# A change to a kernel

A Trainium2 kernel in raw Bass for eight cores. Each change is traced through the code before it is run; then its result is given, and at the end why.

## The inputs

From the reference program:

~~~python
D_MODEL = 1024
BATCH = 4
SEQ = 4096
DEPTH = 1
CHUNK = 64
Q_BLOCK = 128
HEAD_DIM = 64
ROPE_THETA = 10000.0
EPS = 1e-6
N_DIFF_HEADS = 4
DIFF_V_DIM = 2 * HEAD_DIM
DIFF_QK = N_DIFF_HEADS * 2 * HEAD_DIM
DIFF_V = N_DIFF_HEADS * DIFF_V_DIM
N_FOX_HEADS = 8
FOX_W = N_FOX_HEADS * HEAD_DIM
MIX_W = DIFF_V + FOX_W
PROJ_WIDTHS = (DIFF_QK, DIFF_QK, DIFF_V, FOX_W, FOX_W, FOX_W, N_FOX_HEADS)
D_IN = sum(PROJ_WIDTHS)
N_GROUPS = 4
EXPERTS_PER_GROUP = 4
N_EXPERTS = N_GROUPS * EXPERTS_PER_GROUP
TOP_K_IN_GROUP = 2
D_EXPERT = D_MODEL // 2
def setup_inputs(seed: int = 0) -> dict:
    key = jax.random.key(seed)
    ks = jax.random.split(key, 20)
    f32 = jnp.float32
    nrm = lambda k, shape, s: jax.random.normal(k, shape, f32) * s
    gain = lambda k, shape: 1.0 + 0.02 * jax.random.normal(k, shape, f32)
    return {
        "x": jax.random.normal(ks[0], (BATCH, SEQ, D_MODEL), f32),
        "norm_attn_g": gain(ks[1], (DEPTH, D_MODEL)),
        "w_in": nrm(ks[2], (DEPTH, D_MODEL, D_IN), D_MODEL ** -0.5),
        "b_forget": jax.random.uniform(ks[3], (DEPTH, N_FOX_HEADS), f32, 1.0, 4.0),
        "lambda_q1": nrm(ks[4], (DEPTH, HEAD_DIM), 0.1),
        "lambda_k1": nrm(ks[5], (DEPTH, HEAD_DIM), 0.1),
        "lambda_q2": nrm(ks[6], (DEPTH, HEAD_DIM), 0.1),
        "lambda_k2": nrm(ks[7], (DEPTH, HEAD_DIM), 0.1),
        "diff_norm_g": gain(ks[8], (DEPTH, DIFF_V_DIM)),
        "w_out": nrm(ks[9], (DEPTH, MIX_W, D_MODEL), MIX_W ** -0.5),
        "norm_ffn_g": gain(ks[10], (DEPTH, D_MODEL)),
        "router_group_w": nrm(ks[11], (DEPTH, D_MODEL, N_GROUPS), D_MODEL ** -0.5),
        "router_group_b": nrm(ks[12], (DEPTH, N_GROUPS), 0.01),
        "router_expert_w": nrm(ks[13], (DEPTH, D_MODEL, N_EXPERTS), D_MODEL ** -0.5),
        "router_expert_b": nrm(ks[14], (DEPTH, N_EXPERTS), 0.01),
        "w_gate": nrm(ks[15], (DEPTH, N_EXPERTS, D_MODEL, D_EXPERT), D_MODEL ** -0.5),
        "w_up": nrm(ks[16], (DEPTH, N_EXPERTS, D_MODEL, D_EXPERT), D_MODEL ** -0.5),
        "w_down": nrm(ks[17], (DEPTH, N_EXPERTS, D_EXPERT, D_MODEL), D_EXPERT ** -0.5),
        "norm_final_g": gain(ks[18], (D_MODEL,)),
    }
~~~

## The kernel

This version passes the check below. Parts that the changes do not touch are left out, as marked.

~~~python
import numpy as np
import ml_dtypes
from contextlib import ExitStack
import concourse.bass as bass
import concourse.mybir as mybir
from concourse.bass_utils import run_bass_kernel_spmd
F32 = mybir.dt.float32
BF16 = mybir.dt.bfloat16
I32 = mybir.dt.int32
AF = mybir.ActivationFunctionType
ALU = mybir.AluOpType
AX = mybir.AxisListType
EPS = 1e-6
LAM_INIT = 0.8 - 0.6 * 1.0
NEXP = 16
CAP = 512
NSLOT = NEXP * CAP
# ... lines 18 to 46 left out
def build():
# ... lines 48 to 52 left out
    w_in = din("w_in", [1024, 3080])
# ... lines 54 to 75 left out
    wg_d = din("wg", [16, 1024, 512])
    wu_d = din("wu", [16, 1024, 512])
    wd_d = din("wd", [16, 512, 1024])
# ... lines 79 to 84 left out
    with ExitStack() as es:
        uniq = [0]
        def sb(sc, name, shape, dt):
            uniq[0] += 1
            return sc.enter_context(nc.sbuf_tensor("s%d_%s" % (uniq[0], name), list(shape), dt))
        def sem(sc, name):
            uniq[0] += 1
            return sc.enter_context(nc.semaphore("m%d_%s" % (uniq[0], name)))
# ... lines 93 to 107 left out
        def w_cols(ap):
            return ap.rearrange("(c p) n -> p c n", p=128)
# ... lines 110 to 187 left out
        with ExitStack() as pa:
# ... lines 189 to 197 left out
            with ExitStack() as sw:
# ... lines 199 to 229 left out
                with nc.Block() as block:
# ... lines 231 to 247 left out
                    def _(e):
# ... lines 249 to 252 left out
                        for blk in range(NBLK):
                            if blk + 2 < NBLK:
                                sweep_act(e, t, blk + 2)
                            if blk < 8:
                                for tt in range(4):
                                    n = blk * 4 + tt
                                    e.wait_ge(v_done, n + 1)
                                    e.activation(out=Vd[:, n, :, 0:128],
                                                 in_=banks[6 + tt % 2][:].rearrange("p (h d) -> p h d", h=4),
                                                 func=AF.Copy).then_inc(v_kept, 1)
                    @block.vector
                    def _(e):
# ... lines 265 to 281 left out
                        for blk in range(NBLK):
                            if blk + 2 < NBLK:
                                sweep_dve(e, t, blk + 2, hT_free)
                            b2 = blk % 2
                            e.wait_ge(trig_in[b2], 32 * (blk // 2 + 1))
                            for h in range(4):
# ... lines 288 to 292 left out
                                e.tensor_tensor(out=t1[k % 2][:], in0=banks[ba][:], in1=ct[b2][:], op=ALU.mult).then_inc(turned_by, 1)
                                e.wait_ge(projected, 2 * k + 2)
                                e.tensor_tensor(out=t2[k % 2][:], in0=banks[bb][:], in1=sn[b2][:], op=ALU.mult).then_inc(turned_by, 1)
                    @block.gpsimd
                    def _(e):
                        e.dma_start(out=wA[:], in_=w_cols(w_in[:, 512:1024])).then_inc(wA_in, 16)
                        e.dma_start(out=wB[:], in_=w_cols(wks_d)).then_inc(wB_in, 16)
                        e.dma_start(out=wC[:], in_=w_cols(w_in[:, 1024:1536])).then_inc(wC_in, 16)
                        for blk in range(NBLK):
                            if blk == 8:
                                e.wait_ge(projected, 64)
                                e.dma_start(out=wA[:], in_=w_cols(w_in[:, 0:512])).then_inc(wA_in, 16)
                                e.dma_start(out=wB[:], in_=w_cols(wqs_d)).then_inc(wB_in, 16)
# ... lines 306 to 527 left out
        with ExitStack() as pb:
# ... lines 529 to 541 left out
            with ExitStack() as sw:
# ... lines 543 to 565 left out
                with nc.Block() as block:
# ... lines 567 to 576 left out
                    def _(e):
                        e.dma_start(out=wA[:], in_=w_cols(w_in[:, 2048:2560])).then_inc(wA_in, 16)
                        e.dma_start(out=wB[:], in_=w_cols(w_in[:, 2560:3072])).then_inc(wB_in, 16)
                        e.dma_start(out=wF[:], in_=w_cols(w_in[:, 3072:3080])).then_inc(wF_in, 16)
                        e.wait_ge(projected, 32)
                        e.dma_start(out=wA[:], in_=w_cols(w_in[:, 1536:2048])).then_inc(wA_in, 16)
                    @block.scalar
                    def _(e):
                        sweep_act(e, t, 0)
                        sweep_act(e, t, 1)
                        for blk in range(NBLK):
                            if blk + 2 < NBLK:
                                sweep_act(e, t, blk + 2)
                            for hp in range(4):
# ... lines 591 to 594 left out
                                e.activation(out=dst, in_=banks[2 + k % 3][:], func=AF.Copy,
# ... lines 596 to 832 left out
        with ExitStack() as pc:
# ... lines 834 to 841 left out
            with ExitStack() as c1:
# ... lines 843 to 903 left out
                with nc.Block() as block:
                    @block.sync
                    def _(e):
                        e.dma_start(out=rw32[:], in_=w_cols(rw_d)).then_inc(const_in, 16)
# ... lines 908 to 918 left out
                    def _(e):
# ... lines 920 to 926 left out
                        for tk in range(16):
                            for k in range(2):
# ... lines 929 to 933 left out
                                e.activation(out=hmT32[tk % 2][:, 4 * k:4 * k + 4, :], in_=banks[bk][:].rearrange("p (c t) -> p c t", c=4),
                                             func=AF.Copy).then_inc(hm_kept, 1)
# ... lines 936 to 940 left out
                    def _(e):
                        e.dma_start(out=wo[:], in_=w_cols(w_out)).then_inc(wo_in, 16)
# ... lines 943 to 1002 left out
                        e.wait_ge(rt_step, 10)
                        e.scalar_tensor_tensor(out=EL2[:], in0=oh1[:], scalar=-1e30, in1=EL[:], op0=ALU.mult, op1=ALU.add).then_inc(rt_step, 1)
                        e.wait_ge(rt_step, 11)
                        e.tensor_reduce(out=m2[:], in_=EL2[:], axis=AX.X, op=ALU.max).then_inc(rt_step, 1)
                        e.wait_ge(rt_step, 12)
                        e.tensor_tensor(out=oh2[:], in0=EL2[:], in1=bc3(m2, 16), op=ALU.is_equal).then_inc(rt_step, 1)
                        e.wait_ge(rt_step, 13)
                        e.tensor_tensor(out=dd[:], in0=m2[:], in1=m1[:], op=ALU.subtract).then_inc(rt_step, 1)
                        e.wait_ge(rt_exp, 2)
                        e.tensor_scalar(out=w1[:], in0=dd[:], scalar1=1.0, scalar2=None, op0=ALU.add).then_inc(rt_step, 1)
                        e.wait_ge(rt_step, 15)
                        e.reciprocal(out=w1[:], in_=w1[:]).then_inc(rt_step, 1)
                        e.wait_ge(rt_step, 16)
                        e.tensor_tensor(out=w1[:], in0=w1[:], in1=gw[:], op=ALU.mult).then_inc(rt_step, 1)
                        e.wait_ge(rt_step, 17)
                        e.tensor_tensor(out=w2[:], in0=dd[:], in1=w1[:], op=ALU.mult).then_inc(rt_step, 1)
                        e.tensor_copy(out=w12[:, 0, :], in_=w1[:]).then_inc(rt_step, 1)
                        e.tensor_tensor(out=Mb[:], in0=oh1[:], in1=oh2[:], op=ALU.add).then_inc(rt_step, 1)
                        e.wait_ge(rt_step, 18)
                        e.tensor_copy(out=w12[:, 1, :], in_=w2[:]).then_inc(rt_step, 1)
                        e.wait_ge(ranked, 2)
                        e.tensor_reduce(out=cmax[:], in_=banks[1][:, 0:16], axis=AX.X, op=ALU.max).then_inc(rt_step, 1)
                        e.wait_ge(rt_step, 22)
                        e.tensor_scalar(out=cmax[:], in0=cmax[:], scalar1=OVF_AT, scalar2=None, op0=ALU.is_gt).then_inc(rt_step, 1)
                        e.wait_ge(rt_step, 23)
                        e.tensor_copy(out=ovf[:], in_=cmax[:]).then_inc(rt_step, 1)
                        rank = banks[0][:, 0:256].rearrange("p (a b) -> p a b", a=16)
                        e.tensor_tensor(out=slotf[:], in0=rank, in1=ebase[:], op=ALU.add).then_inc(rt_step, 1)
                        e.wait_ge(rt_step, 25)
                        e.tensor_tensor(out=okf[:], in0=slotf[:], in1=ebase[:], op=ALU.subtract).then_inc(rt_step, 1)
                        e.wait_ge(rt_step, 26)
                        e.tensor_scalar(out=okf[:], in0=okf[:], scalar1=float(CAP), scalar2=1.0e6, op0=ALU.is_ge, op1=ALU.mult).then_inc(rt_step, 1)
                        e.wait_ge(rt_step, 27)
                        e.tensor_tensor(out=slotf[:], in0=slotf[:], in1=okf[:], op=ALU.add).then_inc(rt_step, 1)
                        e.wait_ge(rt_step, 28)
                        e.tensor_tensor(out=okf[:], in0=slotf[:], in1=oh1[:], op=ALU.mult).then_inc(rt_step, 1)
                        e.wait_ge(rt_step, 29)
                        e.tensor_reduce(out=posf[:, 0, :], in_=okf[:], axis=AX.X, op=ALU.add).then_inc(rt_step, 1)
                        e.wait_ge(rt_step, 30)
                        e.tensor_tensor(out=okf[:], in0=slotf[:], in1=oh2[:], op=ALU.mult).then_inc(rt_step, 1)
                        e.wait_ge(rt_step, 31)
                        e.tensor_reduce(out=posf[:, 1, :], in_=okf[:], axis=AX.X, op=ALU.add).then_inc(rt_step, 1)
                        e.wait_ge(rt_step, 32)
                        e.tensor_copy(out=pos[:], in_=posf[:]).then_inc(pos_ok, 1)
                        e.tensor_tensor(out=oh1[:], in0=oh1[:], in1=bc3(w1, 16), op=ALU.mult).then_inc(rt_step, 1)
                        e.tensor_tensor(out=oh2[:], in0=oh2[:], in1=bc3(w2, 16), op=ALU.mult).then_inc(rt_step, 1)
                        e.wait_ge(rt_step, 34)
                        e.tensor_tensor(out=comb[:], in0=oh1[:], in1=oh2[:], op=ALU.add)
                    @block.tensor
                    def _(e):
                        e.wait_ge(wo_in, 16)
                        for tk in range(16):
                            for hf in range(2):
                                if tk >= 1:
                                    e.wait_ge(x2_ok, 2 * tk - 1 + hf)
                                mm_group(e, banks[hf][:], [(OT[:, c, tk * 128:(tk + 1) * 128], wo[:, c, hf * 512:(hf + 1) * 512]) for c in range(8)]
                                         ).then_inc(out_done, 1)
                        e.wait_ge(const_in, 16 * 7)
                        for tk in range(16):
                            e.wait_ge(hm_ok, tk + 1)
                            for k in range(2):
                                bk = 2 + 2 * (tk % 2) + k
                                if tk >= 2:
                                    e.wait_ge(hm_kept, 2 * (tk - 2) + k + 1)
                                for c in range(4 * k, 4 * k + 4):
                                    last = e.transpose(out=banks[bk][:, (c % 4) * 128:(c % 4 + 1) * 128],
                                                       in_=hm32[tk % 2][:, c * 128:(c + 1) * 128], identity=identf[:])
                                last.then_inc(hm_turned, 1)
                            e.wait_ge(hm_kept, 2 * tk + 2)
                            if tk >= 2:
                                e.wait_ge(logit_ok, tk - 1)
                            mm_group(e, banks[6 + tk % 2][:, 0:20], [(hmT32[tk % 2][:, c, :], rw32[:, c, :]) for c in range(8)]
                                     ).then_inc(routed, 1)
                        e.wait_ge(rt_step, STEP_MB)
                        for tk in range(16):
                            last = mm_group(e, banks[0][:, tk * 16:(tk + 1) * 16],
                                            [(onesb[:], Mb[:, tp, :]) for tp in range(tk)] + [(ustrict[:], Mb[:, tk, :])])
                        last.then_inc(ranked, 1)
                        mm_group(e, banks[1][:, 0:16], [(onesb[:], Mb[:, tp, :]) for tp in range(16)]).then_inc(ranked, 1)
            with ExitStack() as c2:
# ... lines 1083 to 1089 stand in the diff
                xgT = [sb(c2, "xgT%d" % i, [128, 8, CAP], BF16) for i in range(2)]
                ysb = [sb(c2, "ysb%d" % i, [128, 1024], F32) for i in range(2)]
                ygl = []
                for wb in wgb + wub + wdb:
# ... lines 1094 to 1140 stand in the diff
                    if gq >= 2:
                        e.wait_ge(s["silued"], gq - 1)
                    mm_group(e, banks[bg][:], [(wgb[b2][:, c, ft * 128:(ft + 1) * 128], rhs_of(c)) for c in range(8)]).then_inc(s["gated"], 1)
                    if gq >= 2:
                        e.wait_ge(s["acted"], gq - 1)
                    mm_group(e, banks[bu][:], [(wub[b2][:, c, ft * 128:(ft + 1) * 128], rhs_of(c)) for c in range(8)]).then_inc(s["gated"], 1)
                def act_silu(e, s, gq):
                    e.wait_ge(s["gated"], 2 * gq + 1)
                    if gq >= 2:
                        e.wait_ge(s["acted"], gq - 1)
                    e.activation(out=sg[gq % 2][:], in_=banks[0 if gq % 2 == 0 else 2][:], func=AF.Silu).then_inc(s["silued"], 1)
                def dve_gate(e, s, b2, ft, gq):
                    e.wait_ge(s["silued"], gq + 1)
                    e.wait_ge(s["gated"], 2 * gq + 2)
                    e.tensor_tensor(out=aT[b2][:, ft, :], in0=sg[gq % 2][:], in1=banks[1 if gq % 2 == 0 else 3][:],
                                    op=ALU.mult).then_inc(s["acted"], 1)
                sp = sems_moe("s_")
                xg_in = [sem(c2, "xg_in%d" % i) for i in range(4)]
                xg_turned = sem(c2, "xg_turned")
                xgT_ok = sem(c2, "xgT_ok")
                ys_out = [sem(c2, "ys_out%d" % i) for i in range(2)]
                yg_in = [sem(c2, "yg_in%d" % i) for i in range(NY)]
                yg_used = sem(c2, "yg_used")
# ... lines 1164 to 1172 stand in the diff
                            if q >= 4:
                                e.wait_ge(xg_turned, q - 3)
                            e.dma_start(out=xg[q % 4][:], in_=xs_d[q * 128:(q + 1) * 128, :]).then_inc(xg_in[q % 4], 16)
                    fetch(0)
                    for ex in range(NEXP):
                        if ex + 1 < NEXP:
                            fetch(ex + 1)
                        for j in range(NJ):
                            y = ex * NJ + j
# ... lines 1182 to 1187 stand in the diff
                    e.wait_ge(sp["downed"], 8 * NEXP)
                    for i in range(32):
                        if i >= NY:
                            e.wait_ge(yg_used, 2 * (i - NY + 1))
                        e.indirect_dma_start(out=ygl[i % NY], out_offset=None, in_=ys_d[:, :],
# ... lines 1193 to 1212 stand in the diff
                            q = ex * NJ + j
                            e.wait_ge(xg_turned, q + 1)
                            if ex >= 2:
                                e.wait_ge(sp["gated"], 8 * (ex - 1))
# ... lines 1217 to 1230 stand in the diff
                            y = ex * NJ + j
                            e.wait_ge(sp["downed"], 2 * y + 1)
# ... lines 1233 to 1240 stand in the diff
                        if i % 2 == 1:
                            e.wait_ge(yg_used, 2 * i)
                        for hf in range(2):
                            e.scalar_tensor_tensor(out=x2[:, tk, hf * 512:(hf + 1) * 512], in0=ygl[i % NY][:, hf * 512:(hf + 1) * 512],
                                                   scalar=w12[:, i % 2, tk:tk + 1], in1=x2[:, tk, hf * 512:(hf + 1) * 512],
                                                   op0=ALU.mult, op1=ALU.add).then_inc(yg_used, 1)
                def sparse_pe(e):
                    def turn(ex):
                        for j in range(NJ):
                            q = ex * NJ + j
                            e.wait_ge(xg_in[q % 4], 16 * (q // 4 + 1))
                            if q >= 2:
                                e.wait_ge(xgT_ok, q - 1)
                            pTv = banks[6 + q % 2][:].bitcast(BF16)
                            for c in range(8):
                                last = e.transpose(out=pTv[:, c * 128:(c + 1) * 128], in_=xg[q % 4][:, c * 128:(c + 1) * 128], identity=identb[:])
                            last.then_inc(xg_turned, 1)
                    turn(0)
# ... lines 1259 to 1273 stand in the diff
                                if y >= 1:
# ... lines 1275 to 1293 stand in the diff
                                gq = (ex * 4 + tb) * 4 + ft
                                if tb >= 1 or ex >= 2:
                                    e.wait_ge(de["downed"], 8 * ((ex * 4 + tb) if tb else (ex - 1) * 4))
                                dve_gate(e, de, ex % 2, ft, gq)
                            for tt in range(4):
                                tk = tb * 4 + tt
                                for hf in range(2):
                                    y = ((ex * 4 + tb) * 4 + tt) * 2 + hf
                                    e.wait_ge(de["downed"], y + 1)
                                    if ex >= 1:
                                        e.wait_ge(y_added, y - 31)
# ... lines 1305 to 1319 stand in the diff
                            for tt in range(4):
                                for hf in range(2):
                                    y = ((ex * 4 + tb) * 4 + tt) * 2 + hf
                                    if y >= 4:
                                        e.wait_ge(y_added, y - 3)
                                    mm_group(e, banks[4 + y % 4][:], [(aT[b2][:, ft, tt * 128:(tt + 1) * 128], wdb[b2][:, ft, hf * 512:(hf + 1) * 512])
                                                                      for ft in range(4)]).then_inc(de["downed"], 1)
                with nc.Block() as block:
                    @block.sync
                    def _(e):
                        e.reg_load(br_sp, ovf[0:1, 0:1])
                        with e.If_eq(br_sp, 0):
# ... lines 1332 to 1338 stand in the diff
                        e.reg_load(br_act, ovf[0:1, 0:1])
                        with e.If_eq(br_act, 0):
                            sparse_act(e)
                            e.nop()
                        with e.Else():
                            dense_act(e)
                            e.nop()
                    @block.vector
                    def _(e):
                        e.reg_load(br_dve, ovf[0:1, 0:1])
                        with e.If_eq(br_dve, 0):
                            sparse_dve(e)
                            e.nop()
                        with e.Else():
                            dense_dve(e)
                            e.nop()
                    @block.gpsimd
                    def _(e):
                        e.reg_load(br_pool, ovf[0:1, 0:1])
                        with e.If_eq(br_pool, 0):
# ... lines 1359 to 1364 stand in the diff
                        e.reg_load(br_pe, ovf[0:1, 0:1])
                        with e.If_eq(br_pe, 0):
                            sparse_pe(e)
                            e.nop()
                        with e.Else():
                            dense_pe(e)
                            e.nop()
            with ExitStack() as c3:
                gbn = sb(c3, "gbn", [128, 1024], F32)
                ob = [sb(c3, "ob%d" % i, [128, 1024], F32) for i in range(2)]
                g_in = sem(c3, "g_in")
                squared = sem(c3, "squared")
                rooted = sem(c3, "rooted")
                rs_ok = sem(c3, "rs_ok")
                ob_ok = sem(c3, "ob_ok")
                stored = [sem(c3, "stored%d" % i) for i in range(2)]
                with nc.Block() as block:
                    @block.sync
                    def _(e):
                        e.dma_start(out=gbn[:], in_=g_fin.broadcast_to([128, 1024])).then_inc(g_in, 16)
                        for tk in range(16):
                            e.wait_ge(ob_ok, tk + 1)
                            e.dma_start(out=out[tk * 128:(tk + 1) * 128, :], in_=ob[tk % 2][:]).then_inc(stored[tk % 2], 16)
                        e.wait_ge(stored[0], 16 * 8)
                        e.wait_ge(stored[1], 16 * 8)
                    @block.scalar
                    def _(e):
                        for tk in range(16):
                            if tk >= 1:
                                e.wait_ge(squared, tk)
                            e.activation(out=junk[:], in_=x2[:, tk, :], func=AF.Square, accum_out=ssc[:, tk:tk + 1]).then_inc(squared, 1)
                        e.wait_ge(squared, 16)
                        e.activation(out=ssc[:], in_=ssc[:], func=AF.Sqrt, scale=1.0 / 1024, bias=EPS).then_inc(rooted, 1)
                    @block.vector
                    def _(e):
                        e.wait_ge(rooted, 1)
                        e.reciprocal(out=ssc[:], in_=ssc[:]).then_inc(rs_ok, 1)
                        e.wait_ge(rs_ok, 1)
                        e.wait_ge(g_in, 16)
                        for tk in range(16):
                            if tk >= 2:
                                e.wait_ge(stored[tk % 2], 16 * (tk // 2))
                            e.scalar_tensor_tensor(out=ob[tk % 2][:], in0=x2[:, tk, :], scalar=ssc[:, tk:tk + 1], in1=gbn[:],
                                                   op0=ALU.mult, op1=ALU.mult).then_inc(ob_ok, 1)
    return nc
def _const_tables():
    f32 = np.float32
    inv_freq = (f32(1.0) / (f32(10000.0) ** (np.arange(0, 64, 2, dtype=f32) / f32(64)))).astype(f32)
    pos = np.arange(4096, dtype=f32)
    ang = (pos[:, None] * inv_freq[None, :]).astype(f32)
    cos = np.cos(ang).astype(f32)
    sin = np.sin(ang).astype(f32)
    r = np.arange(128)
    dh = r % 64
    cosT = cos[:, dh % 32].T.copy()
    sgn = np.where(dh < 32, -1.0, 1.0).astype(f32)
    sinT = (sin[:, dh % 32].T * sgn[:, None]).astype(f32)
    return cosT, sinT
def _masks(hf):
    k = np.arange(128)[:, None, None]
    r = np.arange(4)[None, :, None]
    q = np.arange(256)[None, None, :]
    md = np.zeros((128, 2, 4, 256), np.float32)
    mf = np.zeros((128, 2, 4, 256), np.float32)
    for par in range(2):
        if par == 0:
            kb = r
            j = 0 if hf == 0 else 1
        else:
            kb = 4 + r
            j = 3 if hf == 0 else 2
        s = kb * 128 + k
        t = j * 256 + q
        mf[:, par] = np.where(s <= t, 3e38, 0.0)
        md[:, par] = np.where((s // 64) <= (t // 64), 3e38, 0.0)
    return (md.reshape(128, 2, 1024).astype(ml_dtypes.bfloat16),
            mf.reshape(128, 2, 1024).astype(ml_dtypes.bfloat16))
def own_tokens(hf):
    return np.concatenate([np.arange(j * 256, (j + 1) * 256) for j in own_qtiles(hf)])
def prep(inputs):
    f32 = np.float32
    x = np.asarray(inputs["x"], f32)
    w_in = np.ascontiguousarray(np.asarray(inputs["w_in"], f32)[0])
# ... lines 1448 to 1450 left out
    common = {
        "w_in": w_in,
        "wqs": swap_cols(w_in[:, 0:512]),
        "wks": swap_cols(w_in[:, 512:1024]),
# ... lines 1455 to 1505 left out
~~~

## The check

Each version is built for the chip and then run in the instruction-level simulator with its race detector on. The run must end, and the outputs must be finite and agree with the reference within bounds. A version can fail by a data race, a semaphore race, a deadlock, NaN or inf, wrong values, a read of memory that it has not written, or a refusal by the build. The simulator fills memory that was never written with NaN and refuses most reads of bytes that still belong to an earlier tile.

## Change 1, to the kernel above

~~~diff
--- before.py
+++ after.py
@@ -1083,7 +1083,6 @@
                 wgb = [sb(c2, "wgb%d" % i, [128, 8, 512], BF16) for i in range(2)]
                 wub = [sb(c2, "wub%d" % i, [128, 8, 512], BF16) for i in range(2)]
                 wdb = [sb(c2, "wdb%d" % i, [128, 4, 1024], BF16) for i in range(2)]
-                stg = [sb(c2, "stg%d" % i, [128, 1024], F32) for i in range(3)]
                 aT = [sb(c2, "aT%d" % i, [128, 4, 512], BF16) for i in range(2)]
                 sg = [sb(c2, "sg%d" % i, [128, 512], F32) for i in range(2)]
                 xg = [sb(c2, "xg%d" % i, [128, 1024], BF16) for i in range(4)]
@@ -1094,47 +1093,17 @@
                     v = wb[:].rearrange("p a b -> p (a b)").bitcast(F32)
                     ygl += [v[:, 0:1024], v[:, 1024:2048]]
                 NY = len(ygl)
-                def piece_src(ex, k):
-                    if k < 8:
-                        w = wg_d if k < 4 else wu_d
-                        return w[ex, (k % 4) * 256:(k % 4 + 1) * 256, :].rearrange("(c p) n -> p c n", p=128)
-                    return wd_d[ex, (k - 8) * 128:(k - 7) * 128, :]
-                def piece_stage(ex, k):
-                    s = stg[(ex * 12 + k) % 3][:]
-                    return s.rearrange("p (c n) -> p c n", c=2) if k < 8 else s
-                def piece_dst(ex, k):
-                    if k < 8:
-                        w = wgb if k < 4 else wub
-                        return w[ex % 2][:, 2 * (k % 4):2 * (k % 4) + 2, :]
-                    return wdb[ex % 2][:, k - 8, :]
-                CAST_AT = {"ft0": (0, 1), "ft1": (2,), "ft2": (3, 4), "ft3": (5,), "j0": (6, 7), "j1": (8,), "j2": (9, 10, 11), "j3": ()}
-                ALL12 = tuple(range(12))
                 def sems_moe(pfx):
-                    s = {n: sem(c2, pfx + n) for n in ("cast_v", "cast_a", "gated", "silued", "acted", "downed", "y_v", "y_a")}
-                    s["w_in"] = [sem(c2, pfx + "w_in%d" % i) for i in range(3)]
-                    return s
-                def sp_weights(e, s, ex):
-                    for k in ALL12:
-                        q = ex * 12 + k
-                        if q >= 3:
-                            e.wait_ge(s["cast_v"] if (q - 3) % 2 == 0 else s["cast_a"], (q - 3) // 2 + 1)
-                        e.dma_start(out=piece_stage(ex, k), in_=piece_src(ex, k)).then_inc(s["w_in"][q % 3], 16)
-                def cast_v(e, s, ex, ks, gu_each, dn_each):
-                    for k in ks:
-                        if k % 2 == 0:
-                            q = ex * 12 + k
-                            e.wait_ge(s["w_in"][q % 3], 16 * (q // 3 + 1))
-                            if ex >= 2:
-                                e.wait_ge(s["gated"] if k < 8 else s["downed"], (gu_each if k < 8 else dn_each) * (ex - 1))
-                            e.tensor_copy(out=piece_dst(ex, k), in_=piece_stage(ex, k)).then_inc(s["cast_v"], 1)
-                def cast_a(e, s, ex, ks, gu_each, dn_each):
-                    for k in ks:
-                        if k % 2 == 1:
-                            q = ex * 12 + k
-                            e.wait_ge(s["w_in"][q % 3], 16 * (q // 3 + 1))
-                            if ex >= 2:
-                                e.wait_ge(s["gated"] if k < 8 else s["downed"], (gu_each if k < 8 else dn_each) * (ex - 1))
-                            e.activation(out=piece_dst(ex, k), in_=piece_stage(ex, k), func=AF.Copy).then_inc(s["cast_a"], 1)
+                    return {n: sem(c2, pfx + n) for n in ("wg_in", "wu_in", "wd_in", "gated", "silued", "acted", "downed", "y_v", "y_a")}
+                def pool_weights(e, s, ex, gu_each, dn_each):
+                    b2 = ex % 2
+                    if ex >= 2:
+                        e.wait_ge(s["gated"], gu_each * (ex - 1))
+                    e.dma_start(out=wgb[b2][:], in_=w_cols(wg_d[ex])).then_inc(s["wg_in"], 16)
+                    e.dma_start(out=wub[b2][:], in_=w_cols(wu_d[ex])).then_inc(s["wu_in"], 16)
+                    if ex >= 2:
+                        e.wait_ge(s["downed"], dn_each * (ex - 1))
+                    e.dma_start(out=wdb[b2][:], in_=w_cols(wd_d[ex])).then_inc(s["wd_in"], 16)
                 def pe_gate_up(e, s, ex, ft, gq, rhs_of):
                     b2 = ex % 2
                     bg, bu = (0, 1) if gq % 2 == 0 else (2, 3)
@@ -1164,9 +1133,6 @@
                 de = sems_moe("d_")
                 y_added = sem(c2, "y_added")
                 def sparse_sp(e):
-                    for ex in range(NEXP):
-                        sp_weights(e, sp, ex)
-                def sparse_pool(e):
                     def fetch(ex):
                         for j in range(NJ):
                             q = ex * NJ + j
@@ -1182,6 +1148,9 @@
                             e.wait_ge(sp["y_v"], y + 1)
                             e.wait_ge(sp["y_a"], y + 1)
                             e.dma_start(out=ys_d[y * 128:(y + 1) * 128, :], in_=ysb[y % 2][:]).then_inc(ys_out[y % 2], 16)
+                def sparse_pool(e):
+                    for ex in range(NEXP):
+                        pool_weights(e, sp, ex, 8, 8)
                     e.reg_mov(bcreg, NSLOT - 1)
                     e.wait_ge(ys_out[0], 16 * NEXP * NJ // 2)
                     e.wait_ge(ys_out[1], 16 * NEXP * NJ // 2)
@@ -1193,20 +1162,15 @@
                                              in_offset=bass.IndirectOffsetOnAxis(ap=pos[:, i % 2, i // 2:i // 2 + 1], axis=0),
                                              bounds_check=bcreg, oob_is_err=False).then_inc(yg_in[i % NY], 16)
                 def sparse_act(e):
-                    cast_a(e, sp, 0, ALL12, 8, 8)
                     for ex in range(NEXP):
                         for ft in range(4):
                             act_silu(e, sp, ex * 4 + ft)
-                            if ex + 1 < NEXP:
-                                cast_a(e, sp, ex + 1, CAST_AT["ft%d" % ft], 8, 8)
                         for j in range(NJ):
                             y = ex * NJ + j
                             e.wait_ge(sp["downed"], 2 * y + 2)
                             if y >= 2:
                                 e.wait_ge(ys_out[y % 2], 16 * (y // 2))
                             e.activation(out=ysb[y % 2][:, 512:1024], in_=banks[5][:], func=AF.Copy).then_inc(sp["y_a"], 1)
-                            if ex + 1 < NEXP:
-                                cast_a(e, sp, ex + 1, CAST_AT["j%d" % j], 8, 8)
                 def sparse_dve(e):
                     def keep_xgT(ex):
                         for j in range(NJ):
@@ -1217,14 +1181,11 @@
                             e.tensor_copy(out=xgT[ex % 2][:, :, j * 128:(j + 1) * 128],
                                           in_=banks[6 + q % 2][:].bitcast(BF16).rearrange("p (c t) -> p c t", c=8)).then_inc(xgT_ok, 1)
                     keep_xgT(0)
-                    cast_v(e, sp, 0, ALL12, 8, 8)
                     for ex in range(NEXP):
                         for ft in range(4):
                             if ex >= 2:
                                 e.wait_ge(sp["downed"], 8 * (ex - 1))
                             dve_gate(e, sp, ex % 2, ft, ex * 4 + ft)
-                            if ex + 1 < NEXP:
-                                cast_v(e, sp, ex + 1, CAST_AT["ft%d" % ft], 8, 8)
                         if ex + 1 < NEXP:
                             keep_xgT(ex + 1)
                         for j in range(NJ):
@@ -1233,8 +1194,6 @@
                             if y >= 2:
                                 e.wait_ge(ys_out[y % 2], 16 * (y // 2))
                             e.tensor_copy(out=ysb[y % 2][:, 0:512], in_=banks[4][:]).then_inc(sp["y_v"], 1)
-                            if ex + 1 < NEXP:
-                                cast_v(e, sp, ex + 1, CAST_AT["j%d" % j], 8, 8)
                     for i in range(32):
                         tk = i // 2
                         e.wait_ge(yg_in[i % NY], 16 * (i // NY + 1))
@@ -1259,15 +1218,14 @@
                     for ex in range(NEXP):
                         b2 = ex % 2
                         e.wait_ge(xgT_ok, 4 * ex + 4)
-                        e.wait_ge(sp["cast_v"], 6 * ex + 4)
-                        e.wait_ge(sp["cast_a"], 6 * ex + 4)
+                        e.wait_ge(sp["wg_in"], 16 * (ex + 1))
+                        e.wait_ge(sp["wu_in"], 16 * (ex + 1))
                         for ft in range(4):
                             pe_gate_up(e, sp, ex, ft, ex * 4 + ft, lambda c: xgT[b2][:, c, :])
                         if ex + 1 < NEXP:
                             turn(ex + 1)
                         e.wait_ge(sp["acted"], 4 * ex + 4)
-                        e.wait_ge(sp["cast_v"], 6 * ex + 6)
-                        e.wait_ge(sp["cast_a"], 6 * ex + 6)
+                        e.wait_ge(sp["wd_in"], 16 * (ex + 1))
                         for j in range(NJ):
                             y = ex * NJ + j
                             for hf in range(2):
@@ -1275,19 +1233,15 @@
                                     e.wait_ge(sp["y_a"] if hf else sp["y_v"], y)
                                 mm_group(e, banks[4 + hf][:], [(aT[b2][:, ft, j * 128:(j + 1) * 128], wdb[b2][:, ft, hf * 512:(hf + 1) * 512])
                                                                for ft in range(4)]).then_inc(sp["downed"], 1)
-                def dense_sp(e):
+                def dense_pool(e):
                     for ex in range(NEXP):
-                        sp_weights(e, de, ex)
+                        pool_weights(e, de, ex, 32, 32)
                 def dense_act(e):
-                    cast_a(e, de, 0, ALL12, 32, 32)
                     for ex in range(NEXP):
                         for tb in range(4):
                             for ft in range(4):
                                 act_silu(e, de, (ex * 4 + tb) * 4 + ft)
-                            if tb == 0 and ex + 1 < NEXP:
-                                cast_a(e, de, ex + 1, ALL12, 32, 32)
                 def dense_dve(e):
-                    cast_v(e, de, 0, ALL12, 32, 32)
                     for ex in range(NEXP):
                         for tb in range(4):
                             for ft in range(4):
@@ -1305,15 +1259,14 @@
                                     e.scalar_tensor_tensor(out=x2[:, tk, hf * 512:(hf + 1) * 512], in0=banks[4 + y % 4][:],
                                                            scalar=comb[:, tk, ex:ex + 1], in1=x2[:, tk, hf * 512:(hf + 1) * 512],
                                                            op0=ALU.mult, op1=ALU.add).then_inc(y_added, 1)
-                            if tb == 0 and ex + 1 < NEXP:
-                                cast_v(e, de, ex + 1, ALL12, 32, 32)
                 def dense_pe(e):
                     for ex in range(NEXP):
                         b2 = ex % 2
                         for tb in range(4):
                             if tb == 0:
-                                e.wait_ge(de["cast_v"], 6 * ex + 6)
-                                e.wait_ge(de["cast_a"], 6 * ex + 6)
+                                e.wait_ge(de["wg_in"], 16 * (ex + 1))
+                                e.wait_ge(de["wu_in"], 16 * (ex + 1))
+                                e.wait_ge(de["wd_in"], 16 * (ex + 1))
                             for ft in range(4):
                                 pe_gate_up(e, de, ex, ft, (ex * 4 + tb) * 4 + ft, lambda c: hmT[:, c, tb * 512:(tb + 1) * 512])
                             e.wait_ge(de["acted"], (ex * 4 + tb) * 4 + 4)
@@ -1332,7 +1285,6 @@
                             sparse_sp(e)
                             e.nop()
                         with e.Else():
-                            dense_sp(e)
                             e.nop()
                     @block.scalar
                     def _(e):
@@ -1359,6 +1311,7 @@
                             sparse_pool(e)
                             e.nop()
                         with e.Else():
+                            dense_pool(e)
                             e.nop()
                     @block.tensor
                     def _(e):
~~~

### Trace

1. Hunks in order.
 - `stg` (three [128,1024] F32 tiles, 12 KiB per partition) is removed.
 - The piece and cast helpers, `CAST_AT`, and semaphores `cast_v`, `cast_a`, `w_in[3]` go; `sems_moe` now makes `wg_in`, `wu_in`, `wd_in`. New `pool_weights` issues three casting DMAs per expert into `wgb`, `wub`, `wdb`.
 - `sparse_sp` loses the weight loop and takes `fetch` and the `ys_d` stores, formerly the start of `sparse_pool`.
 - `sparse_pool` is now the weight loop followed by the gather.
 - `sparse_act`, `sparse_dve`, `dense_act`, `dense_dve` lose their casts.
 - `sparse_pe` and `dense_pe` wait on the new semaphores.
 - `dense_sp` becomes `dense_pool`, and the SP and Pool Else branches change with it.

2. Operand legality. `wg_d` is declared `din("wg", [16, 1024, 512])`; the old code staged it in F32 `stg`, so its dtype is F32. `wgb` is BF16, so the DMA casts. The Trainium skill's DMA page ties a cast to SWDGE, issued from GpSimd. `pool_weights` is called only from `sparse_pool` and `dense_pool`, both under `@block.gpsimd`. The passing kernel has the same form: `e.dma_start(out=wA[:], in_=w_cols(w_in[:, 512:1024]))` under gpsimd, with `w_in` declared by the same `din`.

3. Shapes. `w_cols(wg_d[ex])` turns [1024,512] into p=128, c=8, n=512, matching `wgb` [128,8,512]. `w_cols(wd_d[ex])` turns [512,1024] into [128,4,1024], matching `wdb`. The old layout placed piece k=1, rows 256..511, at c=2..3 with row (c p); the new row c*128+p is the same. For wd, old piece k-8 held rows (k-8)*128+p at c=k-8, also the same. On the SBUF side partitions are dim 0.

4. Moved DMAs on SP. `fetch` reads `xs_d` into `xg[q % 4]`, BF16. Is `xs_d` BF16, since a cast would be refused on SP? Its declaration is left out. In this block the old SP queue carried only F32 to F32 copies, while Pool could have cast. Names suggest the scatter wrote BF16 rows, but the line is not printed. `ys_d` is gathered into `ygl`, F32 views, and stored from `ysb`, F32; its dtype is not printed either. An F32 `ys_d` is consistent with the bitcast of weight buffers to F32 for `ygl`.

5. DRAM order across engines. `xs_d` is presumably written by an indirect scatter from Pool in block c1. Does the first `fetch` on SP stay ordered after it? The read formerly sat on Pool at the start of the c2 block; an issue order on Pool would not itself have given completion. `pos_ok` guards the scatter, and the wait for its end is in lines left out. If c1 waits the scatter's semaphore on Pool before the block closes, and the block ends with an engine join, SP is covered. `reg_load(br_sp, ovf[0:1, 0:1])` on SP already reads an SBUF value written by Vector in c1 with no wait in this block, so the passing code depends on the block join covering SP. The scatter's own wait remains unseen.

6. Stores to `ys_d` on SP and the gather on Pool. Before it, Pool waits `e.wait_ge(ys_out[0], 16 * NEXP * NJ // 2)` and the same on `ys_out[1]`: with NJ = 4 that is 16*32 = 512 each. Stores y=0..63 give 32 per parity, 32*16 = 512. Now the waits really cross engines and are full counts. `ys_out` waits by Act and Vector at y: `16 * (y // 2)`; y=2 needs 16 on parity 0, from store 0. Store y and y+2 on one parity: store y+2 waits `y_v >= y+3`, which follows the copy that waited for store y. So increments on one semaphore are serial.

7. The gather overwrites the weight buffers through `ygl`. Pool waits `sp["downed"]` >= 8*16 = 128: all matmuls on the weights have finished. Last writes: the `wg`, `wu` DMAs for ex 14 and 15 must have landed; PE waited `wg_in >= 256`, `wd_in >= 256` before matmuls, so `downed` 128 implies they landed. Ordered. Every `ygl` view spans 16 KiB... correction: `wgb` is 8*512*2 = 8 KiB, so each gives two 4 KiB views, six buffers, NY = 12, unchanged.

8. Semaphore race on `wg_in`. Weights for ex=0 and ex=1 are issued back to back with no wait, both incrementing `wg_in` by 16. PE for ex=0 waits `e.wait_ge(sp["wg_in"], 16 * (ex + 1))`, that is 16. Can ex=1's partial increments meet it? The DMA page says so directly: two DMAs in flight sharing one semaphore let a `16·(k+1)` wait pass before DMA k has fully landed, because the later DMA's early engine completions fill the count, and nothing orders the two. Is there any wait between? For ex=0 the order is wg0, wu0, wd0, wg1, wu1, wd1; `if ex >= 2` skips both waits for ex=0 and ex=1. So six DMAs are in flight, two on each semaphore, on `wgb[0]` and `wgb[1]`. Nothing separates them.

9. Does the passing code contain the same pattern? `wA_in` in phase a: the second `wA` load waits `projected >= 64`, which follows the use of the first load. `xg_in` has one semaphore per slot, four of them; `yg_in` one per slot; old `w_in` three, one per slot, with the reload behind a cast that waited on the earlier load. `const_in` is shared but its printed wait is for the total, `16 * 7`. So the old design kept one semaphore per in-flight buffer, and this change breaks that: buffers are two, the semaphore is one.

10. Middle trip. ex=2 waits `gated >= 8`, all gate/up matmuls of ex 0; that implies `wg_in` reached 16, not that wg1 landed. wg2 may fly with wg1, and the wait for 32 is again ambiguous. The `wd` pair behaves likewise: wd2 waits `downed >= 8` and may meet wd1 in flight.

11. Remaining checks: deadlock. Pool at ex=2 waits `gated >= 8`, which needs `wg_in`, `wu_in` at 16 and `xgT_ok` at 4. SP fetches feed `xg_in`, `turn(0)`, and `keep_xgT(0)`. SP `fetch(1)` q=4 waits `xg_turned >= 1`; PE turns 0..3 first. Stores for ex 0 need `fetch(1)` issued first: q=7 waits `xg_turned >= 4`, given by `turn(0)`. `fetch(2)` q=8 waits `xg_turned >= 5`, from `turn(1)`, which PE runs after ex 0's gate/up. No cycle. Pool's wd2 wait of `downed >= 8` needs stores on SP, a different queue. Reuse of `wgb[0]` at ex=2 by `gated >= 8` covers all eight groups; dense 32 covers 4*4*2 gated, and `downed` 32 per expert equals 4*4*2.

12. The dense branch has the same pair on `de["wg_in"]`. A race detector that looks at which increments can satisfy a wait meets the ambiguity at the first wait, 16 with two 16s outstanding. The data race on `wgb[0]`, PE reading while wg0 may be unfinished, is the consequence of the same fault.

13. Weighing. Steps 4 and 5 rest on unseen lines. The finding of step 8 is present on every schedule: from the first expert, two unordered Pool DMAs increment one semaphore that PE waits on midway. The forecast is a semaphore race, on `wg_in`, `wu_in` or `wd_in`, with a reported data race on the weight buffer as the nearest alternative.

Verdict before the run: it fails with a semaphore race (chance of passing: 13 in 100).

### Result

The version failed with a semaphore race.

~~~text
SemaphoreRace: PE (I-25176) waits for semaphore $200 m269_s_wg_in >= 16, which can be met by Pool (I-24920) (incremented it to 16) and also by Pool (I-24923) (incremented it to 32): on hardware the wait may pass after either.
~~~

## Trying a fix

Step 8 found this fault: PE's `m269_s_wg_in >= 16` can be met by Pool I-24920, expert 0's load, or Pool I-24923, expert 1's, which raises it to 32. The `wu_in`, `wd_in` and dense copies share it; each buffer slot needs its own semaphore.

~~~diff
--- before.py
+++ after.py
@@ -1095,14 +1095,17 @@
                 NY = len(ygl)
                 def sems_moe(pfx):
-                    return {n: sem(c2, pfx + n) for n in ("wg_in", "wu_in", "wd_in", "gated", "silued", "acted", "downed", "y_v", "y_a")}
+                    s = {n: sem(c2, pfx + n) for n in ("gated", "silued", "acted", "downed", "y_v", "y_a")}
+                    for n in ("wg_in", "wu_in", "wd_in"):
+                        s[n] = [sem(c2, pfx + n + str(i)) for i in range(2)]
+                    return s
                 def pool_weights(e, s, ex, gu_each, dn_each):
                     b2 = ex % 2
                     if ex >= 2:
                         e.wait_ge(s["gated"], gu_each * (ex - 1))
-                    e.dma_start(out=wgb[b2][:], in_=w_cols(wg_d[ex])).then_inc(s["wg_in"], 16)
-                    e.dma_start(out=wub[b2][:], in_=w_cols(wu_d[ex])).then_inc(s["wu_in"], 16)
+                    e.dma_start(out=wgb[b2][:], in_=w_cols(wg_d[ex])).then_inc(s["wg_in"][b2], 16)
+                    e.dma_start(out=wub[b2][:], in_=w_cols(wu_d[ex])).then_inc(s["wu_in"][b2], 16)
                     if ex >= 2:
                         e.wait_ge(s["downed"], dn_each * (ex - 1))
-                    e.dma_start(out=wdb[b2][:], in_=w_cols(wd_d[ex])).then_inc(s["wd_in"], 16)
+                    e.dma_start(out=wdb[b2][:], in_=w_cols(wd_d[ex])).then_inc(s["wd_in"][b2], 16)
                 def pe_gate_up(e, s, ex, ft, gq, rhs_of):
                     b2 = ex % 2
@@ -1219,6 +1222,6 @@
                         b2 = ex % 2
                         e.wait_ge(xgT_ok, 4 * ex + 4)
-                        e.wait_ge(sp["wg_in"], 16 * (ex + 1))
-                        e.wait_ge(sp["wu_in"], 16 * (ex + 1))
+                        e.wait_ge(sp["wg_in"][b2], 16 * (ex // 2 + 1))
+                        e.wait_ge(sp["wu_in"][b2], 16 * (ex // 2 + 1))
                         for ft in range(4):
                             pe_gate_up(e, sp, ex, ft, ex * 4 + ft, lambda c: xgT[b2][:, c, :])
@@ -1226,5 +1229,5 @@
                             turn(ex + 1)
                         e.wait_ge(sp["acted"], 4 * ex + 4)
-                        e.wait_ge(sp["wd_in"], 16 * (ex + 1))
+                        e.wait_ge(sp["wd_in"][b2], 16 * (ex // 2 + 1))
                         for j in range(NJ):
                             y = ex * NJ + j
@@ -1265,7 +1268,7 @@
                         for tb in range(4):
                             if tb == 0:
-                                e.wait_ge(de["wg_in"], 16 * (ex + 1))
-                                e.wait_ge(de["wu_in"], 16 * (ex + 1))
-                                e.wait_ge(de["wd_in"], 16 * (ex + 1))
+                                e.wait_ge(de["wg_in"][b2], 16 * (ex // 2 + 1))
+                                e.wait_ge(de["wu_in"][b2], 16 * (ex // 2 + 1))
+                                e.wait_ge(de["wd_in"][b2], 16 * (ex // 2 + 1))
                             for ft in range(4):
                                 pe_gate_up(e, de, ex, ft, (ex * 4 + tb) * 4 + ft, lambda c: hmT[:, c, tb * 512:(tb + 1) * 512])
~~~

On one slot, the load for `ex + 2` follows a `gated` or `downed` count that PE gives only after its wait for expert `ex`, so no later increment can meet that wait. Six semaphores are added, two more than the passing kernel's total and likely within the 256 on the core, of which some are reserved. The main residual risk is a hidden fault in the DMAs moved to SP, whose ordering after the scatter rests on left-out lines. Chance of passing: 85 in 100.

The patched version passed the check.

The pass confirms that per-slot semaphores cure the fault the check named: no load that a wait on a weight semaphore does not count can now meet that wait. The patched version was not run on a chip. No order between DMAs is added and the casting loads stay on Pool; the price is six more semaphores than the failing version. The forecast's ordering of the scatter rested on left-out lines, and the output does not show whether the run took the Else arms, the only place where the `de` semaphores are used.

## Why change 1 failed

Where a wait for at least a count counts the increments of loads, an increment that it does not count is safe only when ordered after the wait or after the increments that the wait counted. The second load here was ordered after neither. Before the change, three semaphores, one per staging slot, and the cast waits before each reload gave that order.

A chip could be harmed too. The Trainium skill's DMA page gives the reason: up to 16 engines finish independently, so the later DMA's early increments can fill the count before the first has landed, and PE may read stale weights.

The trace in hindsight. Step 8 decided it, and step 9 rightly contrasted the printed slot-per-semaphore design. Step 8 misplaces the six DMAs in flight: only two of them go to `wgb[0]` and `wgb[1]`, and the others go to `wub` and `wdb`. Step 9's "one semaphore per in-flight buffer" is too broad, since `const_in` is the exception it names itself.

Steps 4 and 5 rested on left-out lines (the dtype of `xs_d` and `ys_d`, the scatter's final wait). The patched version keeps `fetch` and the `ys_d` stores on SP, so its pass closes both, the dtypes at the build and the scatter's wait for the simulator; for that wait the chip is not thereby settled. The data race named in steps 12 and 13 as a consequence was not reported. The `de` semaphores of step 12 are not in the message.

To carry over. When several loads share a semaphore and a consumer waits for only some of them, check that each load not counted by a wait is ordered after that wait, or after the increments that the wait counts. If it is not, add that order, or give each buffer its own semaphore and keep each reload behind the wait for the buffer's earlier load.
